# A change to a kernel

A Trainium2 kernel in raw Bass. Each change is traced through the code before it is run; then its result is given, and at the end why.

## The inputs

From the reference program:

~~~python
D_MODEL = 1024
BATCH = 1
SEQ = 256
DEPTH = 2
CHUNK = 64
Q_BLOCK = 2 * CHUNK
N_META = 16
HEAD_DIM = 64
ATT_W = D_MODEL // 2
ATT_HEADS = ATT_W // HEAD_DIM
CONV_W = D_MODEL // 4
CONV_K = 31
POOL_W = D_MODEL // 4
POOL_WINDOWS = (2, 4, 8, 16)
POOL_GROUPS = len(POOL_WINDOWS)
POOL_GROUP_W = POOL_W // POOL_GROUPS
N_BRANCH = 3
IN_W = 3 * ATT_W + ATT_HEADS + 2 * CONV_W + POOL_W + N_BRANCH * D_MODEL
D_FF = ((8 * D_MODEL // 3 + 127) // 128) * 128
N_EXPERTS = 8
TOP_K = 2
D_FF_EXPERT = 7 * D_MODEL // 2
N_DENSE = (DEPTH + 1) // 2
N_MOE = DEPTH // 2
NEG_INF = -1e30
kernel_name = "hybrid_fox_conformer_pool_moe_trunk"
_drawn_inputs = setup_inputs
def setup_inputs(seed: int = 0) -> dict:
    key = jax.random.key(seed)
    ks = iter(jax.random.split(key, 32))
    nrm = lambda shape, s: jax.random.normal(next(ks), shape, jnp.float32) * s
    gain = lambda shape: 1.0 + nrm(shape, 0.02)
    return {
        "x": nrm((BATCH, SEQ, D_MODEL), 1.0),
        "meta": nrm((N_META, D_MODEL), 1.0),
        "norm_mix": gain((DEPTH, D_MODEL)),
        "w_in": nrm((DEPTH, D_MODEL, IN_W), D_MODEL ** -0.5),
        "b_in": nrm((DEPTH, IN_W), 0.02),
        "q_norm": gain((DEPTH, HEAD_DIM)),
        "k_norm": gain((DEPTH, HEAD_DIM)),
        "w_attn_o": nrm((DEPTH, ATT_W, D_MODEL), ATT_W ** -0.5),
        "conv_w": nrm((DEPTH, CONV_K, CONV_W), CONV_K ** -0.5),
        "conv_b": nrm((DEPTH, CONV_W), 0.02),
        "conv_ln_g": gain((DEPTH, CONV_W)),
        "conv_ln_b": nrm((DEPTH, CONV_W), 0.02),
        "w_conv_o": nrm((DEPTH, CONV_W, D_MODEL), CONV_W ** -0.5),
        "pool_w": nrm((DEPTH, POOL_GROUPS, POOL_GROUP_W, POOL_GROUP_W), POOL_GROUP_W ** -0.5),
        "pool_scale": gain((DEPTH, POOL_W)),
        "w_pool_o": nrm((DEPTH, POOL_W, D_MODEL), POOL_W ** -0.5),
        "w_out": nrm((DEPTH, D_MODEL, D_MODEL), D_MODEL ** -0.5),
        "norm_ffn": gain((DEPTH, D_MODEL)),
        "w_ff_gate": nrm((N_DENSE, D_MODEL, D_FF), D_MODEL ** -0.5),
        "w_ff_up": nrm((N_DENSE, D_MODEL, D_FF), D_MODEL ** -0.5),
        "w_ff_down": nrm((N_DENSE, D_FF, D_MODEL), D_FF ** -0.5),
        "w_router": nrm((N_MOE, D_MODEL, N_EXPERTS), D_MODEL ** -0.5),
        "b_router": nrm((N_MOE, N_EXPERTS), 0.01),
        "w_e_gate": nrm((N_MOE, N_EXPERTS, D_MODEL, D_FF_EXPERT), D_MODEL ** -0.5),
        "w_e_up": nrm((N_MOE, N_EXPERTS, D_MODEL, D_FF_EXPERT), D_MODEL ** -0.5),
        "w_e_down": nrm((N_MOE, N_EXPERTS, D_FF_EXPERT, D_MODEL), D_FF_EXPERT ** -0.5),
    }
def setup_inputs(seed=0):
    import zlib
    import numpy as np
    out = dict(_drawn_inputs(seed))
    spreads = {}
    factors = {'q_norm': 4.259,
     'k_norm': 3.847,
     'pool_scale': 2.718,
     'conv_b': 3.209,
     'conv_ln_g': 3.131,
     'conv_ln_b': 4.129,
     'b_router': 2.857}
    for name, (base, spread) in spreads.items():
        noise = np.random.default_rng([zlib.crc32(name.encode()), seed]).standard_normal(out[name].shape)
        drawn = base * np.exp(spread * noise) if base else spread * noise
        out[name] = __import__('jax').numpy.asarray(drawn.astype(out[name].dtype))
    for name, factor in factors.items():
        out[name] = (out[name] * factor).astype(out[name].dtype)
    return out
~~~

## The kernel

This version passes the check below. Parts that the changes do not touch are left out, as marked.

~~~python
from contextlib import ExitStack
import numpy as np
import concourse.bass as bass
from concourse import mybir
ALU = mybir.AluOpType
ACT = mybir.ActivationFunctionType
F32 = mybir.dt.float32
F32R = mybir.dt.float32r
I32 = mybir.dt.int32
U32 = mybir.dt.uint32
AX_X = mybir.AxisListType.X
P = 128
BANK = 512
BANKS = 8
def trunk_program(nc, x, meta, norm_mix, w_in, b_in, q_norm, k_norm, w_attn_o, conv_w, conv_b, conv_ln_g,
                  conv_ln_b, w_conv_o, pool_w, pool_scale, w_pool_o, w_out, norm_ffn, w_ff_gate, w_ff_up,
                  w_ff_down, w_router, b_router, w_e_gate, w_e_up, w_e_down, out):
    _, SEQ, D = x.shape
    META = meta.shape[0]
    DEPTH, _, IN_W = w_in.shape
    HD = q_norm.shape[1]
    ATT_W = w_attn_o.shape[1]
    HEADS = ATT_W // HD
    TAPS, CONV_W = conv_w.shape[1:]
    GROUPS, GW = pool_w.shape[1:3]
    POOL_W = GROUPS * GW
    D_FF = w_ff_gate.shape[2]
    EXPERTS, D_FE = w_e_gate.shape[1], w_e_gate.shape[3]
    L = META + SEQ
    assert DEPTH == 2 and SEQ == 2 * P and META == 16 and 2 * HD == P and 2 * GW == P
    KD = D // P
    QT = ATT_W // P
    CT = CONV_W // P
    PT_ = POOL_W // P
    GT = 3 * KD
    FT = D_FF // P
# ... lines 37 to 45 left out
    TOK = [(0, META), (META, P), (META + P, P)]
    S_COL = {2: (0, L), 1: (L, META + P), 0: (L + META + P, META)}
    SW = L + META + P + META
# ... lines 49 to 59 left out
        for i, part in enumerate("qkv"):
# ... lines 61 to 76 left out
    RING = 3
# ... lines 78 to 85 left out
    ESEQ += [("d", FB - 1, h) for h in range(2)]
    EB = len(ESEQ)
    epos = {b: n for n, b in enumerate(ESEQ)}
    assert EB % RAW == 0 and EB % SPLIT == 0
# ... lines 90 to 111 stand in the diff
            order += [("gate", l, GATES_H + 2 * h + 1), ("pt", l, h), ("ptm", l, h)]
        order += [("yc", l, d) for d in range(KD)] + [("pv", l, HEADS - 1)]
        order += [("yp", l, d) for d in range(KD)] + [("ya", l, d) for d in range(KD)]
# ... lines 115 to 122 stand in the diff
    NU = len(order)
    F_PG, F_T, F_O = 2, 3, 3 + FB
    EF = F_O + 4
    U_PG, U_H, U_T, U_O = 2, 3, 4, 3 + 2 * FB
    EU = U_O + 4
    ctx = ExitStack()
    with ctx:
# ... lines 130 to 133 left out
        psum = [ctx.enter_context(nc.psum_tensor(f"bank{i}", [P, BANK], F32)) for i in range(BANKS)]
# ... lines 135 to 137 left out
        ident = sb("ident", [P, P])
        ones = sb("ones", [P, P])
        mean_ones = sb("mean_ones", [P, P])
        head_ones = sb("head_ones", [P, P])
        tri = sb("tri", [P, 3, L])
# ... lines 143 to 150 left out
        pw = sb("pw", [P, DEPTH, PT_, P])
# ... lines 152 to 158 left out
        ls = sb("ls", [P, 3 * HEADS])
        ftok = sb("ftok", [P, 3 * HEADS])
        frow = sb("frow", [HEADS, L])
# ... lines 162 to 180 left out
        def at(plan, name, shape, dt=F32, over=None):
# ... lines 182 to 187 left out
        top["mixers"] = top["ffn"] = base + 4 * RING * HB
        gates = at("mixers", "gates", [P, 3, KD, L])
        qkT = at("mixers", "qkT", [P, 2 * QT, L])
        fbm = at("mixers", "fbm", [P, HEADS, SW])
        mT = qkT
# ... lines 193 to 198 stand in the diff
        assert top["ffn"] <= top["mixers"]
        hn_hi = at("mixers", "hn_hi", [P, KD, L], F32R)
        hn_lo = at("mixers", "hn_lo", [P, KD, L], F32R)
        m_hi, m_lo = hn_hi, hn_lo
        vT = at("mixers", "vT", [P, QT, L])
# ... lines 204 to 216 left out
        hid = at("mixers", "hidden", [P, CT, L], over="cy")
# ... lines 218 to 227 left out
        rms = at("mixers", "rms", [P, 2, L])
        rstd = at("mixers", "rstd", [P, 2, L])
        silu = at("mixers", "silu", [P, 2, L])
# ... lines 231 to 252 left out
        s_par = [sem(f"params_loaded{l}") for l in range(DEPTH)]
# ... lines 254 to 256 left out
        block_high = sem("block_high_part")
        block_low = sem("block_low_part")
# ... lines 259 to 265 left out
        hid_high = sem("hidden_high_part")
        hid_ready = sem("hidden_ready")
        landed = [sem(f"expert_block_landed{i}") for i in range(RAW)]
        psum_ready = sem("psum_ready")
# ... lines 270 to 275 left out
        pool_step = sem("pool_step")
# ... lines 277 to 288 left out
        qk_sq = sem("qk_sq")
        qk_root = sem("qk_root")
        qk_ready = sem("qk_ready")
        fg_log = sem("forget_log")
        ls_ready = sem("log_sigmoid_ready")
# ... lines 294 to 300 left out
        silu_ready = sem("silu_ready")
# ... lines 302 to 311 left out
        sel_ready = sem("selection_ready")
        e_full = sem("expert_unit_ready")
        e_taken = sem("expert_units_taken")
        hi_ready = sem("high_part_ready")
# ... lines 316 to 322 stand in the diff
            def __init__(self, make):
                self.make, self.n = make, 0
            def before(self, name):
                while self.n < NB and splittable(self.n) < (unit[name] if name else NU):
                    self.make(self.n)
                    self.n += 1
# ... lines 329 to 332 left out
        def block_parts(name):
            n = index[name]
            _, _, k, c = blocks[n]
            return [w[:, n % SPLIT, 0:k * c].rearrange("p (k n) -> p k n", k=k) for w in (w_hi, w_lo)]
        C_MIX, C_FFN = 0, KD
        C_Q = 2 * KD
        C_K = C_Q + QT
        C_V = C_K + QT
# ... lines 341 to 350 left out
        def pcol(l, c):
            return par[:, 2 * l, c:c + 1]
# ... lines 353 to 364 left out
        for i in range(FT // 2):
            last_unit["ff_gate", i] = ("ffg", 2 * i + 1)
            last_unit["ff_up", i] = ("ffu", 2 * i + 1)
        KB = (FT + 3) // 4
        for half in range(2):
            last_unit["ff_down", half, KB - 1] = ("ffd", 4 * half + 3)
            for k in range(KB - 1):
# ... lines 372 to 378 stand in the diff
            return unit[last_unit[name]]
        def wait_used(eng, n):
            name = blocks[n][0]
            if name in down_used_at:
                eng.wait_ge(down_used, down_used_at[name])
            else:
                eng.wait_ge(psum_ready, unit[last_unit[name]] + 1)
        def free_unit(eng, name):
            n = unit[name]
            if n >= BANKS:
                eng.wait_ge(taken, n - BANKS + 1)
            return psum[n % BANKS]
        def ready_unit(eng, name):
            eng.wait_ge(psum_ready, unit[name] + 1)
            return psum[unit[name] % BANKS]
        def wait_taken(eng, name):
            eng.wait_ge(taken, unit[name] + 1)
# ... lines 396 to 411 left out
        class Steps:
            def __init__(self, eng, semaphore):
                self.eng, self.semaphore, self.n = eng, semaphore, 0
# ... lines 415 to 418 left out
            def settle(self, n=None):
                self.eng.wait_ge(self.semaphore, self.n if n is None else n)
        def load_params(eng, l):
            r = rows[:, 2 * l, :]
            for at, src in ((C_MIX, norm_mix[l]), (C_FFN, norm_ffn[l]), (C_Q, b_in[l, 0:COL_F]),
                            (C_CONV, b_in[l, COL_CONV:IN_W]), (C_CB, conv_b[l]), (C_LG, conv_ln_g[l]),
                            (C_LB, conv_ln_b[l]), (C_PS, pool_scale[l])):
# ... lines 426 to 440 stand in the diff
            sp.dma_start(xload, x[0].rearrange("(j p) n -> p j n", p=P)).then_inc(s_x, 16)
            sp.dma_start(mload, meta).then_inc(s_x, 16)
            for n, (name, src, k, cols_) in enumerate(blocks):
                if n >= RING:
# ... lines 445 to 450 stand in the diff
                    sp.dma_start(wr[:, :, :], w_router[0].rearrange("(k p) n -> p k n", p=P)).then_inc(s_par[1], 16)
                    sp.dma_start(br_bc[:, :], b_router.broadcast_to([P, EXPERTS])).then_inc(s_par[1], 16)
            def expert_block(e, b):
                kind, i, h = ESEQ[b]
                if kind == "d":
                    r = (2 * i + h) * 2 * P
                    src = w_e_down[0][bass.ds(e, 1), r:r + 2 * P, :].rearrange("a (k p) n -> p (a k) n", p=P)
                else:
                    w, r = (w_e_gate if kind == "g" else w_e_up), h * D // 2
                    src = w[0][bass.ds(e, 1), r:r + D // 2, i * BANK:(i + 1) * BANK].rearrange("a (k p) n -> p (a k) n", p=P)
                dst = raw[:, b % RAW, :].rearrange("p (k n) -> p k n", k=2 if kind == "d" else 4)
                sp.dma_start(dst, src).then_inc(landed[b % RAW], 16)
            for b in range(RAW):
                if b < RING:
                    sp.wait_ge(block_low, max(n for n in range(NB) if n % RING == b) + 1)
                elif b == RING:
                    sp.wait_ge(psum_ready, unit["out", DEPTH - 1, 0] + 1)
# ... lines 468 to 490 left out
        def _(pool):
# ... lines 492 to 506 left out
            def low_part(n):
                pool.wait_ge(block_high, n + 1)
                pool.tensor_tensor(block_shape(w_lo, n % SPLIT, n), block_shape(raw, n % RING, n),
                                   block_shape(w_hi, n % SPLIT, n).bitcast(F32), ALU.subtract).then_inc(block_low, 1)
            split = Splitter(low_part)
            for l in range(DEPTH):
                if l > 0:
                    split.before(("norm", l))
                    pool.wait_ge(psum_ready, unit["norm", l] + 1)
                steps.did(pool.memset(psa[:, :, 0:PAD_P], 0.0))
                steps.did(pool.memset(psb[:, :, 0:PAD_P], 0.0))
                split.before(("pool", l, PT_ - 1))
                wait_taken(pool, ("pool", l, PT_ - 1))
                def shifted(dst, src, n, tiles):
# ... lines 521 to 530 stand in the diff
                    steps.settle()
                    steps.did(pool.tensor_scalar(poolo[b:b + GW, c, PAD_P:], total[b:b + GW, c, 2 * PAD_P:], 1.0 / w, None, ALU.mult))
                    if l == 0 and g == 0:
# ... lines 534 to 539 stand in the diff
                split.before(("fbc", l, HEADS - 1))
                wait_taken(pool, ("fbc", l, HEADS - 1))
                steps.did(pool.tensor_copy(fbm[:, :, S_COL[1][0]:S_COL[1][0] + S_COL[1][1]], fbm[:, :, 0:S_COL[1][1]]))
                steps.settle()
                steps.did(pool.tensor_copy(fbm[0:META, :, S_COL[0][0]:S_COL[0][0] + META], fbm[0:META, :, 0:META]))
# ... lines 545 to 554 left out
        def _(pe):
            def need(name):
                pe.wait_ge(block_low, index[name] + 1)
            def project(name, w, c0, rhs, kts, t0=0):
                bank = free_unit(pe, name)
                for kt in range(kts):
                    x_h, x_l = rhs(kt)
                    for n, (w_part, x) in enumerate(((w[0], x_h), (w[0], x_l), (w[1], x_h))):
                        mm = nc.tensor.matmul(bank[:, t0:L], w_part[:, kt, c0:c0 + P], x, start=(kt == 0 and n == 0), stop=(kt == kts - 1 and n == 2))
                mm.then_inc(psum_ready, 1)
            def projects(part, l, first, last, rhs, t0=0):
                for i in range(first, last):
                    if i % 2 == 0:
                        need((part, l, i // 2))
                    project((part, l, i), block_parts((part, l, i // 2)), i % 2 * P, rhs[0] if i == first else rhs[1], KD, t0)
            def norm_sum(name, k):
                bank = free_unit(pe, name)
                for kt in range(KD):
                    pe.wait_ge(sq_ready, k * KD + kt + 1)
                    mm = nc.tensor.matmul(bank[:, 0:L], ones[:, :], sq[:, kt, :], start=(kt == 0), stop=(kt == KD - 1))
# ... lines 575 to 578 left out
            for kt in range(KD):
# ... lines 580 to 584 left out
                tr.then_inc(psum_ready, 1)
            def turn_params(l):
                pe.wait_ge(s_par[l], 16 * N_PAR[l])
                for n, height in ((2 * l, NA), (2 * l + 1, NT)):
                    bank = free_unit(pe, ("param", n))
                    nc.tensor.transpose(bank[:, 0:height], rows[0:height, n, :], ident[0:height, 0:height]).then_inc(psum_ready, 1)
            for l in range(DEPTH):
# ... lines 592 to 595 left out
                def normed(kt):
                    return hn_hi[:, kt, :], hn_lo[:, kt, :]
                def wait_normed(kt):
                    pe.wait_ge(hn_ready, 2 * l * KD + kt + 1)
                    return normed(kt)
                projects("conv", l, 0, 2 * CT, (wait_normed, normed))
# ... lines 602 to 607 stand in the diff
                    mm = nc.tensor.matmul(bank[:, 0:L], mean_ones[:, :], cy[:, c, :], start=(c == 0), stop=(c == CT - 1))
# ... lines 609 to 615 stand in the diff
                    mm = nc.tensor.matmul(bank[:, 0:L], mean_ones[:, :], csq[:, c, :], start=(c == 0), stop=(c == CT - 1))
                mm.then_inc(psum_ready, 1)
                for c in range(PT_):
# ... lines 619 to 628 stand in the diff
                        mm = nc.tensor.matmul(bank[0:n, j * HEADS:(j + 1) * HEADS], hn[:, kt, a:a + n], wf[:, l, kt, :],
                                              start=(kt == 0), stop=(kt == KD - 1))
                mm.then_inc(psum_ready, 1)
                for j, (a, n) in enumerate(TOK):
                    bank = free_unit(pe, ("vtok", l, j))
                    wait_taken(pe, ("v", l, QT - 1))
                    for i in range(QT):
                        tr = nc.tensor.transpose(bank[0:n, i * P:(i + 1) * P], vT[:, i, a:a + n], ident[:, :])
                    tr.then_inc(psum_ready, 1)
# ... lines 638 to 667 stand in the diff
                    if h == 0:
                        pe.wait_ge(qk_ready, (l + 1) * 2 * QT)
                    for j in score_tiles(l):
                        a, n = TOK[j]
                        c0, keys = S_COL[j]
                        mm = nc.tensor.matmul(bank[0:n, c0:c0 + keys], qkT[b:b + HD, i, a:a + n], qkT[b:b + HD, QT + i, 0:keys],
                                              start=True, stop=True)
                    mm.then_inc(psum_ready, 1)
                def turn_probs(h):
# ... lines 677 to 682 left out
                    nc.tensor.transpose(bank[:, 2 * P:3 * P], s[:, c2 + META + P:c2 + L], ident[:, :]).then_inc(psum_ready, 1)
# ... lines 684 to 722 left out
                    return mixed(kt)
                projects("out", l, 0, KD, (wait_mixed, mixed), t0)
                if l == 0:
                    norm_sum(("norm", "ffn"), 1)
# ... lines 727 to 737 stand in the diff
                            need(("ff_down", half, k))
                            w = block_parts(("ff_down", half, k))
                            ks = min(4, FT - 4 * k)
                            for d in range(4):
                                if k == 0:
                                    banks.append(free_unit(pe, ("ffd", 4 * half + d)))
                                for kt in range(ks):
# ... lines 745 to 747 left out
                                    for n, (w_part, x) in enumerate(((w[0], hid_hi), (w[0], hid_lo), (w[1], hid_hi))):
                                        mm = nc.tensor.matmul(banks[d][:, 0:L], w_part[:, kt, d * P:(d + 1) * P], x[:, f, :],
                                                              start=(f == 0 and n == 0), stop=(f == FT - 1 and n == 2))
                                if k == KB - 1:
                                    mm.then_inc(psum_ready, 1)
# ... lines 753 to 765 left out
            for j in range(2):
                a = TOK[j + 1][0]
                for kt in range(KD):
                    mm = nc.tensor.matmul(bank[:, j * EXPERTS:(j + 1) * EXPERTS], hT[:, kt, a:a + P], wrg[:, kt, :],
# ... lines 770 to 773 left out
            for c, terms in enumerate((((strict, 0),), ((ones[:, :], 0), (strict, 1)), ((ones[:, :], 0), (ones[:, :], 1)))):
                if c == 2:
                    mm.then_inc(split_used, SPLIT)
                for n, (lhs, j) in enumerate(terms):
                    mm = nc.tensor.matmul(bank[:, c * EXPERTS:(c + 1) * EXPERTS], lhs, mask[:, j, 0:EXPERTS],
# ... lines 779 to 784 left out
            def split_matmuls(bank, terms, w_h, w_l, first, last):
                n, total = 0, 3 * len(terms)
                for which in range(2):
                    for x_h, x_l, k, c in terms:
                        for lhs in ((x_h, x_l), (x_h,))[which]:
                            w = (w_h, w_l)[which]
                            mm = nc.tensor.matmul(bank[:, :], lhs, w[:, k, c:c + BANK], start=(first and n == 0), stop=(last and n == total - 1))
                            n += 1
                return mm
            with pe.Fori(0, jobs) as job:
# ... lines 795 to 798 left out
                for u in range(2):
                    bank = psum[4 + u]
                    for d in range(4):
                        kt = 4 * u + d
                        for j in range(2):
                            mm = nc.tensor.matmul(bank[:, d * P:(d + 1) * P], xs[:, j, kt * P:(kt + 1) * P],
# ... lines 805 to 820 left out
                def down(i):
                    wait_etaken(pe, job, U_T + 2 * i)
                    for h in range(2):
                        b = epos["d", i, h]
                        block_split(b)
                        for half in range(2):
                            terms = [(act_hi[:, f * P:(f + 1) * P], act_lo[:, f * P:(f + 1) * P], f - 2 * h, half * BANK)
                                     for f in range(2 * h, 2 * h + 2)]
                            mm = split_matmuls(psum[6 + half], terms, weight_rows(w_hi, b), weight_rows(w_lo, b),
# ... lines 830 to 847 left out
                        wait_etaken(pe, job, U_O + u - 2)
                    nc.tensor.matmul(psum[4 + u % 2][:, :], pgT[:, j * P:(j + 1) * P], ytok[:, half * BANK:(half + 1) * BANK],
                                     start=True, stop=True).then_inc(e_full, 1)
        @block.scalar
# ... lines 852 to 858 stand in the diff
                    wait_used(act_e, n - SPLIT)
                a_(block_shape(w_hi, n % SPLIT, n), block_shape(raw, n % RING, n), ACT.Copy).then_inc(block_high, 1)
            split = Splitter(high_part)
            def high_normed(n):
                for kt in range(KD):
                    act_e.wait_ge(hn_raw, n * KD + kt + 1)
                    a_(hn_hi[:, kt, :], hn[:, kt, :], ACT.Copy).then_inc(hn_high, 1)
            def root(n):
                split.before((("norm", 0), ("norm", "ffn"), ("norm", 1))[n])
                wait_taken(act_e, (("norm", 0), ("norm", "ffn"), ("norm", 1))[n])
                a_(rms[:, 0, :], rms[:, 0, :], ACT.Sqrt).then_inc(root_ready, 1)
            def squares(n):
                for kt in range(KD):
                    split.before(residual(n, kt))
                    wait_taken(act_e, residual(n, kt))
                    a_(sq[:, kt, :], hT[:, kt, :], ACT.Square).then_inc(sq_ready, 1)
            for l in range(DEPTH):
# ... lines 876 to 879 left out
                for c in range(CT):
                    split.before(("conv", l, CT + c))
                    wait_taken(act_e, ("conv", l, CT + c))
                    a_(conv_in[:, CT + c, :], conv_in[:, CT + c, :], ACT.Sigmoid).then_inc(glu_gate, 1)
# ... lines 884 to 890 stand in the diff
                    a_(csq[:, c, :], cy[:, c, :], ACT.Square).then_inc(centred_sq, 1)
                split.before(("var", l))
                wait_taken(act_e, ("var", l))
                a_(rms[:, 1, :], rms[:, 1, :], ACT.Sqrt).then_inc(ln_root, 1)
                for c in range(CT):
# ... lines 896 to 905 stand in the diff
                steps.settle()
# ... lines 907 to 912 stand in the diff
                    bank = ready_unit(act_e, ("pv", l, h))
                    a_(att_hi[b:b + HD, h // 2, t0:], bank[b:b + HD, t0:L], ACT.Copy).then_inc(att_high, 1)
                for h in range(HEADS):
                    s = sc[:, h % 2, :]
                    split.before(("s", l, h))
                    for n, j in enumerate(score_tiles(l)):
                        m, (c0, keys) = TOK[j][1], S_COL[j]
                        act_e.wait_ge(max_ready, scored(l, h, n) + 1)
                        a_(s[0:m, c0:c0 + keys], s[0:m, c0:c0 + keys], ACT.Exp, bias=nmax[0:m, h % 2, j:j + 1],
                           accum_out=rsum[0:m, h % 2, j:j + 1]).then_inc(exp_ready, 1)
                    act_e.wait_ge(rinv_ready, l * HEADS + h + 1)
# ... lines 924 to 930 left out
                wait_taken(act_e, ("gate", l, GT - 1))
                for b in (1, 2, 0):
                    for d in range(0, KD, 4):
                        g = gates[:, b, d:d + 4, t0:]
                        a_(g, g, ACT.Sigmoid).then_inc(gate_ready, 1)
                high_values(HEADS - 1)
                for d in range(KD):
                    split.before(("ya", l, d))
                    act_e.wait_ge(m_raw, l * KD + d + 1)
                    a_(m_hi[:, d, t0:], mT[:, d, t0:], ACT.Copy).then_inc(m_high, 1)
                if l == 0:
# ... lines 942 to 956 stand in the diff
                if j > 0:
                    act_e.wait_ge(ss_ready, j)
                a_(tok_sq, hacc[:, j, :], ACT.Square, accum_out=ss[:, j:j + 1]).then_inc(ss_ready, 1)
            act_e.wait_ge(sms_ready, 1)
            a_(srt[:, :], sms[:, :], ACT.Sqrt).then_inc(srt_ready, 1)
            act_e.wait_ge(gap_ready, 1)
            a_(pexp[:, :], gap[:, :], ACT.Exp).then_inc(pexp_ready, 1)
            act_e.wait_ge(routed, 3)
            jobs = act_e.value_load(n_jobs[0:1, 0:1], min_val=EXPERTS, max_val=MAX_JOBS)
            with act_e.Fori(0, jobs) as job:
                split = [0]
                def high_parts(upto):
                    for b in range(split[0], min(upto + 1, EB)):
                        act_e.wait_ge(landed[b % RAW], job * (16 * (EB // RAW)) + 16 * (b // RAW + 1))
                        wait_split_used(act_e, job, b - SPLIT)
                        a_(w_hi[:, b % SPLIT, :], raw[:, b % RAW, :], ACT.Copy).then_inc(hi_ready, 1)
# ... lines 973 to 992 left out
        def _(dve):
# ... lines 994 to 996 left out
            def frees(name, instruction, count=1):
                assert unit[name] == freed[0], (name, freed[0])
                freed[0] += count
                instruction.then_inc(taken, count)
# ... lines 1001 to 1024 left out
                    frees(("param", n), v.tensor_copy(par[:, n, 0:height], bank[:, 0:height]))
# ... lines 1026 to 1042 left out
            for l in range(DEPTH):
# ... lines 1044 to 1067 left out
                                ins.then_inc(conv_done, 1)
                per = -(-TAPS // (2 * QT - 1))
                for i in range(2 * QT):
                    name = ("qk"[i // QT], l, i % QT)
# ... lines 1072 to 1086 stand in the diff
                steps.did(v.reciprocal(rstd[:, 1, :], rms[:, 1, :]))
                steps.settle()
                for c in range(CT):
                    v.scalar_tensor_tensor(cy[:, c, :], cy[:, c, :], pcol(l, C_LG + c), rstd[:, 1, :], ALU.mult, ALU.mult).then_inc(ln_scaled, 1)
# ... lines 1091 to 1095 left out
                for c in range(PT_):
                    v.tensor_tensor(pool_lo[:, c, :], poolo[:, c, :], pool_hi[:, c, :].bitcast(F32), ALU.subtract).then_inc(pool_split, 1)
                for c in range(CT):
                    dve.wait_ge(conv_act, 2 * (l * CT + c + 1))
# ... lines 1100 to 1106 stand in the diff
                    steps.did(v.reciprocal(rstd[:, i % 2, :], silu[:, i % 2, :]))
                    steps.settle()
                    v.scalar_tensor_tensor(qkT[:, i, :], qkT[:, i, :], qgain[:, i // QT:i // QT + 1], rstd[:, i % 2, :],
                                           ALU.mult, ALU.mult).then_inc(qk_ready, 1)
                def take_gate(g):
                    bank = ready_unit(dve, ("gate", l, g))
                    frees(("gate", l, g), v.tensor_scalar(gates[:, g // KD, g % KD, t0:], bank[:, t0:L], pcol(l, C_GATE + g), None, ALU.add))
# ... lines 1114 to 1116 left out
                frees(("fg", l), v.tensor_tensor(fg[:, 2 * HEADS:], bank[:, 2 * HEADS:3 * HEADS], bf_bc[:, l, :], ALU.add))
                for j, (_, n) in enumerate(TOK):
                    bank = ready_unit(dve, ("vtok", l, j))
                    if j == 0:
                        dve.wait_ge(pool_mix, (l + 1) * PT_)
# ... lines 1122 to 1146 stand in the diff
                for h in range(HEADS):
                    bank = ready_unit(dve, ("s", l, h))
                    tiles = score_tiles(l)
                    for j in tiles:
                        m, (c0, keys) = TOK[j][1], S_COL[j]
# ... lines 1152 to 1185 left out
                for d in range(KD):
                    gated("ya", 0, 2, d)
                    wait_taken(dve, ("ya", l, d))
                    v.tensor_tensor(mT[:, d, t0:], gates[:, 0, d, t0:], gates[:, 1, d, t0:], ALU.add).then_inc(m_raw, 1)
# ... lines 1190 to 1192 left out
                for d in range(KD):
                    bank = ready_unit(dve, ("out", l, d))
                    frees(("out", l, d), v.tensor_tensor(hT[:, d, t0:], bank[:, t0:L], hT[:, d, t0:], ALU.add))
                if l == 0:
                    norm(("norm", "ffn"), 1, 0, C_FFN)
                    def low_hidden(f):
# ... lines 1199 to 1211 stand in the diff
                        frees(("ffd", d), v.tensor_tensor(hT[:, d, :], bank[:, 0:L], hT[:, d, :], ALU.add))
            steps.did(v.tensor_tensor(wrg[:, :, :], wr[:, :, :],
                                      par[:, 2 * (DEPTH - 1), C_FFN:C_FFN + KD].unsqueeze(2).broadcast_to([P, KD, EXPERTS]), ALU.mult))
            v.tensor_copy(lg[:, :, :], pos[:, :, 0:8]).then_inc(wrg_ready, 1)
# ... lines 1216 to 1222 left out
            v.tensor_scalar(sms[:, :], ss[:, :], 1.0 / D, EPS_RMS, ALU.mult, ALU.add).then_inc(sms_ready, 1)
# ... lines 1224 to 1291 left out
            with dve.Fori(0, jobs) as job:
                split = [0]
# ... lines 1294 to 1321 left out
                part = dve.value_load(job_table[0:1, 1, bass.ds(job + 1, 1)], min_val=0, max_val=1)
# ... lines 1323 to 1343 left out
~~~

## The check

Each version is built for the chip and then run in the instruction-level simulator with its race detector on. The run must end, and the outputs must be finite and agree with the reference within bounds. A version can fail by a data race, a semaphore race, a deadlock, NaN or inf, wrong values, a read of memory that it has not written, or a refusal by the build. The simulator fills memory that was never written with NaN and refuses most reads of bytes that still belong to an earlier tile.

## Change 1, to the kernel above

~~~diff
--- before.py
+++ after.py
@@ -90,22 +90,23 @@
     MAX_JOBS = EXPERTS + 2 * SEQ // (P + 1)
     TABLE = MAX_JOBS + 1
     order = []
-    GATES_F, GATES_H = 5, GT - 2 * HEADS
+    GATES_F, GATES_H = 2, GT - 2 * HEADS
+    QK_AFTER = [(0, 1), (2,), (3,), (4,), (5,), (6,), (7,), ()]
+    assert 2 * QT == 8 == GATES_H
     for kt in range(KD):
         order.append(("x", kt))
     for l in range(DEPTH):
         order += [("norm", l)] + ([("param", 0), ("param", 1)] if l == 0 else [])
         order += [("conv", l, i) for i in range(2 * CT)] + [("pool", l, i) for i in range(PT_)]
         order += [("q", l, i) for i in range(QT)] + [("k", l, i) for i in range(QT)]
-        order += [("mean", l)] + ([("param", 2), ("param", 3)] if l == 0 else [])
-        order += [("v", l, i) for i in range(QT)]
+        order += [("v", l, 0), ("mean", l)] + ([("param", 2), ("param", 3)] if l == 0 else [])
+        order += [("v", l, i) for i in range(1, QT)]
         order += [("var", l)] + [("mix", l, i) for i in range(PT_)]
-        order += [("qk_ms", l, i) for i in range(2 * QT)]
         order += [("fg", l)] + [("vtok", l, j) for j in range(3)]
-        order += [("gate", l, g) for g in range(GATES_F)]
-        order += [("ftok", l), ("frow", l)] + [("gate", l, GATES_F)]
-        order += [("fbc", l, h) for h in range(HEADS)]
-        order += [("gate", l, g) for g in range(GATES_F + 1, GATES_H)]
+        for g in range(GATES_H):
+            order += [("gate", l, g)] + [("qk_ms", l, i) for i in QK_AFTER[g]]
+            order += [("ftok", l), ("frow", l)] if g == GATES_F else []
+            order += [("fbc", l, h) for h in range(HEADS)] if g == GATES_F + 1 else []
         for h in range(HEADS):
             order += [("s", l, h), ("gate", l, GATES_H + 2 * h)]
             order += [("pv", l, h - 1)] if h else []
@@ -115,8 +116,8 @@
         order += [("out", l, d) for d in range(KD)]
         if l == 0:
             order += [("norm", "ffn")]
-            for f in range(FT):
-                order += [("ffg", f), ("ffu", f)]
+            for f in range(0, FT, 2):
+                order += [("ffg", f), ("ffg", f + 1), ("ffu", f), ("ffu", f + 1)]
             order += [("ffd", d) for d in range(KD)]
     order += [("htok", n) for n in range(4)] + [("logit",), ("pos",)]
     unit = {name: n for n, name in enumerate(order)}
@@ -193,6 +194,7 @@
         hn = at("mixers", "hn", [P, KD, L], over="gates")
         load_at = at("mixers", "loaded", [P, 3 * D], over="fbm")
         xload = load_at[:, 0:2 * D].rearrange("p (j n) -> p j n", j=2)
+        qk_squares = gates[:, 2, :, :]
         mload = load_at[0:META, 2 * D:3 * D]
         hid_hi = at("ffn", "hid_hi", [P, FT, L], F32R)
         hid_lo = at("ffn", "hid_lo", [P, FT, L], F32R)
@@ -316,7 +318,7 @@
         lo_ready = sem("low_part_ready")
         split_used = sem("split_block_used")
         e_scalar = sem("expert_scalar_step")
-        N_PAR = [15 + 4, 15 + 4 + 2]
+        N_PAR = [15, 15 + 2]
         def tokens_of(l):
             return 0 if l == 0 else META
         class Splitter:
@@ -372,7 +374,7 @@
                 down_used_at["ff_down", half, k] = half * (KB - 1) + k + 1
         def splittable(n):
             if n < SPLIT:
-                return unit["x", KD - 1] + 0.5
+                return unit["x", (KD // 2, KD - 1, KD - 1)[n]] + 0.5
             name = blocks[n - SPLIT][0]
             if name in down_used_at:
                 return unit["ffd", 4 * name[1]] - 1 + (name[2] + 1) / (KB + 1)
@@ -426,15 +428,14 @@
                 v = src.rearrange("(r p) -> r p", p=P)
                 eng.dma_start(r[at:at + v.shape[0], :], v).then_inc(s_par[l], 16)
             for at, src in ((C_QN, q_norm), (C_KN, k_norm)):
-                for b in range(2):
-                    eng.dma_start(r[at:at + 1, b * HD:(b + 1) * HD], src[l:l + 1, :]).then_inc(s_par[l], 16)
+                eng.dma_start(r[at:at + 1, :].rearrange("o (b n) -> o b n", b=2), src[l:l + 1, :].unsqueeze(1).broadcast_to([1, 2, HD])).then_inc(s_par[l], 16)
             eng.dma_start(rows[0:NT, 2 * l + 1, :], conv_w[l].rearrange("k (c p) -> (k c) p", p=P)).then_inc(s_par[l], 16)
             eng.dma_start(bf_bc[:, l, :], b_in[l:l + 1, COL_F:COL_CONV].broadcast_to([P, HEADS])).then_inc(s_par[l], 16)
             eng.dma_start(wf[:, l], w_in[l][:, COL_F:COL_CONV].rearrange("(k p) n -> p k n", p=P)).then_inc(s_par[l], 16)
             eng.wait_ge(pw_zeroed, 1)
-            for g in range(GROUPS):
-                b = GW * (g % 2)
-                eng.dma_start(pw[b:b + GW, l, g // 2, b:b + GW], pool_w[l, g]).then_inc(s_par[l], 16)
+            for odd in range(2):
+                b = GW * odd
+                eng.dma_start(pw[b:b + GW, l, :, b:b + GW], pool_w[l].rearrange("(c h) i j -> h i c j", h=2)[odd]).then_inc(s_par[l], 16)
         block = ctx.enter_context(nc.Block())
         @block.sync
         def _(sp):
@@ -445,6 +446,8 @@
                     sp.wait_ge(block_low, n - RING + 1)
                 dst = block_shape(raw, n % RING, n).rearrange("p (k n) -> p k n", k=k)
                 sp.dma_start(dst, src).then_inc(slot_full[n % RING], 16)
+                if n == RING - 1:
+                    load_params(sp, 0)
                 if n == 2 * RING:
                     for l in range(1, DEPTH):
                         load_params(sp, l)
@@ -521,10 +524,13 @@
                     steps.settle()
                     steps.did(pool.tensor_tensor(dst[:, tiles, PAD_P:], src[:, tiles, PAD_P:],
                                                  src[:, tiles, PAD_P - n:PAD_P + L - n], ALU.add))
+                split.before(("q", l, 0))
                 shifted(psa, ppad, 1, slice(0, 2))
                 shifted(psb, psa, 2, slice(0, 2))
+                split.before(("q", l, 2))
                 shifted(psa, psb, 4, slice(1, 2))
                 shifted(psb, psa, 8, slice(1, 2))
+                split.before(("k", l, 0))
                 for g in range(GROUPS):
                     b, c, w = GW * (g % 2), g // 2, 2 ** (g + 1)
                     total = (psa, psb)[g % 2]
@@ -534,6 +540,8 @@
                         pool.wait_ge(rcnt_ready, 1)
                     steps.did(pool.tensor_tensor(poolo[b:b + GW, c, 0:PAD_P], total[b:b + GW, c, PAD_P:2 * PAD_P],
                                                  rcnt[b:b + GW, c, :], ALU.mult))
+                    if g % 2:
+                        split.before((("k", l, 2), ("v", l, 0))[g // 2])
                 steps.settle()
                 for c in range(PT_):
                     pool.tensor_tensor(poolo[:, c, :], poolo[:, c, :], ppad[:, c, PAD_P:], ALU.subtract).then_inc(pool_mix, 1)
@@ -602,6 +610,7 @@
                 projects("pool", l, 0, PT_, (normed, normed))
                 for part in "qk":
                     projects(part, l, 0, QT, (normed, normed))
+                projects("v", l, 0, 1, (normed, normed))
                 bank = free_unit(pe, ("mean", l))
                 for c in range(CT):
                     pe.wait_ge(conv_done, l * CT + c + 1)
@@ -609,7 +618,7 @@
                 mm.then_inc(psum_ready, 1)
                 if l == 0:
                     turn_params(1)
-                projects("v", l, 0, QT, (normed, normed))
+                projects("v", l, 1, QT, (normed, normed))
                 bank = free_unit(pe, ("var", l))
                 for c in range(CT):
                     pe.wait_ge(centred_sq, l * CT + c + 1)
@@ -619,10 +628,6 @@
                     bank = free_unit(pe, ("mix", l, c))
                     pe.wait_ge(pool_mix, l * PT_ + c + 1)
                     nc.tensor.matmul(bank[:, 0:L], pw[:, l, c, :], poolo[:, c, :], start=True, stop=True).then_inc(psum_ready, 1)
-                for i in range(2 * QT):
-                    bank = free_unit(pe, ("qk_ms", l, i))
-                    pe.wait_ge(qk_sq, l * 2 * QT + i + 1)
-                    nc.tensor.matmul(bank[:, 0:L], head_ones[:, :], fbm[:, i, 0:L], start=True, stop=True).then_inc(psum_ready, 1)
                 bank = free_unit(pe, ("fg", l))
                 for j, (a, n) in enumerate(TOK):
                     for kt in range(KD):
@@ -638,30 +643,33 @@
                 def gate_tile(g):
                     rhs = lambda kt: (hn_hi[:, kt, t0:], hn_lo[:, kt, t0:])
                     projects("gate", l, g, g + 1, (rhs, rhs), t0)
-                for g in range(GATES_F):
+                for g in range(GATES_H):
                     gate_tile(g)
-                pe.wait_ge(ls_ready, l + 1)
-                bank = free_unit(pe, ("ftok", l))
-                for j, (a, n) in enumerate(TOK):
-                    for i in range(j + 1):
-                        m = TOK[i][1]
-                        mm = nc.tensor.matmul(bank[0:n, j * HEADS:(j + 1) * HEADS], tri[0:m, i, a:a + n],
-                                              ls[0:m, i * HEADS:(i + 1) * HEADS], start=(i == 0), stop=(i == j))
-                mm.then_inc(psum_ready, 1)
-                bank = free_unit(pe, ("frow", l))
-                for i, (a, n) in enumerate(TOK):
-                    mm = nc.tensor.matmul(bank[0:HEADS, 0:L], ls[0:n, i * HEADS:(i + 1) * HEADS], tri[0:n, i, :],
-                                          start=(i == 0), stop=(i == 2))
-                mm.then_inc(psum_ready, 1)
-                gate_tile(GATES_F)
-                for h in range(HEADS):
-                    bank = free_unit(pe, ("fbc", l, h))
-                    if h == 0:
-                        wait_taken(pe, ("frow", l))
-                    nc.tensor.matmul(bank[:, 0:L], ident[0:HEADS, h:h + 1].broadcast_to([HEADS, P]), frow[:, :],
-                                     start=True, stop=True).then_inc(psum_ready, 1)
-                for g in range(GATES_F + 1, GATES_H):
-                    gate_tile(g)
+                    for i in QK_AFTER[g]:
+                        bank = free_unit(pe, ("qk_ms", l, i))
+                        pe.wait_ge(qk_sq, l * 2 * QT + i + 1)
+                        nc.tensor.matmul(bank[:, 0:L], head_ones[:, :], qk_squares[:, i, :], start=True, stop=True).then_inc(psum_ready, 1)
+                    if g == GATES_F:
+                        pe.wait_ge(ls_ready, l + 1)
+                        bank = free_unit(pe, ("ftok", l))
+                        for j, (a, n) in enumerate(TOK):
+                            for i in range(j + 1):
+                                m = TOK[i][1]
+                                mm = nc.tensor.matmul(bank[0:n, j * HEADS:(j + 1) * HEADS], tri[0:m, i, a:a + n],
+                                                      ls[0:m, i * HEADS:(i + 1) * HEADS], start=(i == 0), stop=(i == j))
+                        mm.then_inc(psum_ready, 1)
+                        bank = free_unit(pe, ("frow", l))
+                        for i, (a, n) in enumerate(TOK):
+                            mm = nc.tensor.matmul(bank[0:HEADS, 0:L], ls[0:n, i * HEADS:(i + 1) * HEADS], tri[0:n, i, :],
+                                                  start=(i == 0), stop=(i == 2))
+                        mm.then_inc(psum_ready, 1)
+                    if g == GATES_F + 1:
+                        for h in range(HEADS):
+                            bank = free_unit(pe, ("fbc", l, h))
+                            if h == 0:
+                                wait_taken(pe, ("frow", l))
+                            nc.tensor.matmul(bank[:, 0:L], ident[0:HEADS, h:h + 1].broadcast_to([HEADS, P]), frow[:, :],
+                                             start=True, stop=True).then_inc(psum_ready, 1)
                 def scores(h):
                     b, i = HD * (h % 2), h // 2
                     bank = free_unit(pe, ("s", l, h))
@@ -727,11 +735,11 @@
                     def ffn_normed(kt):
                         pe.wait_ge(hn_ready, KD + kt + 1)
                         return normed(kt)
-                    for f in range(FT):
+                    for i in range(FT // 2):
                         for part, name in (("ff_gate", "ffg"), ("ff_up", "ffu")):
-                            if f % 2 == 0:
-                                need((part, f // 2))
-                            project((name, f), block_parts((part, f // 2)), f % 2 * P, ffn_normed if f == 0 else normed, KD)
+                            need((part, i))
+                            for f in (2 * i, 2 * i + 1):
+                                project((name, f), block_parts((part, i)), f % 2 * P, ffn_normed if (name, f) == ("ffg", 0) else normed, KD)
                     for half in range(2):
                         banks = []
                         for k in range(KB):
@@ -852,7 +860,6 @@
         def _(act_e):
             a_ = nc.scalar.activation
             steps = Steps(act_e, act_step)
-            load_params(act_e, 0)
             def high_part(n):
                 act_e.wait_ge(slot_full[n % RING], 16 * (n // RING + 1))
                 if n >= SPLIT:
@@ -884,7 +891,7 @@
                 for i in range(2 * QT):
                     split.before(("qk"[i // QT], l, i % QT))
                     wait_taken(act_e, ("qk"[i // QT], l, i % QT))
-                    a_(fbm[:, i, 0:L], qkT[:, i, :], ACT.Square).then_inc(qk_sq, 1)
+                    a_(qk_squares[:, i, :], qkT[:, i, :], ACT.Square).then_inc(qk_sq, 1)
                 split.before(("mean", l))
                 wait_taken(act_e, ("mean", l))
                 for c in range(CT):
@@ -896,10 +903,6 @@
                     act_e.wait_ge(ln_scaled, l * CT + c + 1)
                     for dst in (conv_hi, csq):
                         a_(dst[:, c, :], cy[:, c, :], ACT.Silu, bias=pcol(l, C_LB + c)).then_inc(conv_act, 1)
-                for i in range(2 * QT):
-                    split.before(("qk_ms", l, i))
-                    wait_taken(act_e, ("qk_ms", l, i))
-                    a_(silu[:, i % 2, :], rms[:, i % 2, :], ACT.Sqrt).then_inc(qk_root, 1)
                 split.before(("fg", l))
                 wait_taken(act_e, ("fg", l))
                 steps.did(a_(fga[:, :], fg[:, :], ACT.Abs))
@@ -907,6 +910,10 @@
                 steps.did(a_(fge[:, :], fga[:, :], ACT.Exp, scale=-1.0))
                 steps.settle()
                 a_(fgl[:, :], fge[:, :], ACT.Ln, bias=ones[:, 0:1]).then_inc(fg_log, 1)
+                for i in range(2 * QT):
+                    split.before(("qk_ms", l, i))
+                    wait_taken(act_e, ("qk_ms", l, i))
+                    a_(silu[:, i % 2, :], rms[:, i % 2, :], ACT.Sqrt).then_inc(qk_root, 1)
                 def high_values(h):
                     b = HD * (h % 2)
                     split.before(("pv", l, h))
@@ -942,15 +949,17 @@
                     squares(1)
                     root(1)
                     high_normed(1)
-                    for f in range(FT):
-                        split.before(("ffg", f))
-                        bank = ready_unit(act_e, ("ffg", f))
-                        if f >= 2:
-                            wait_taken(act_e, ("ffu", f - 2))
-                        a_(silu[:, f % 2, :], bank[:, 0:L], ACT.Silu).then_inc(silu_ready, 1)
-                        split.before(("ffu", f))
-                        wait_taken(act_e, ("ffu", f))
-                        a_(hid_hi[:, f, :], hid[:, f % 2, :], ACT.Copy).then_inc(hid_high, 1)
+                    for i in range(FT // 2):
+                        for f in (2 * i, 2 * i + 1):
+                            split.before(("ffg", f))
+                            bank = ready_unit(act_e, ("ffg", f))
+                            if f >= 2:
+                                wait_taken(act_e, ("ffu", f - 2))
+                            a_(silu[:, f % 2, :], bank[:, 0:L], ACT.Silu).then_inc(silu_ready, 1)
+                        for f in (2 * i, 2 * i + 1):
+                            split.before(("ffu", f))
+                            wait_taken(act_e, ("ffu", f))
+                            a_(hid_hi[:, f, :], hid[:, f % 2, :], ACT.Copy).then_inc(hid_high, 1)
             split.before(None)
             for j in range(2):
                 wait_taken(act_e, ("htok", 2 * j + 1))
@@ -1072,15 +1081,18 @@
                     bank = ready_unit(dve, name)
                     frees(name, v.tensor_scalar(qkT[:, i, :], bank[:, 0:L], pcol(l, C_Q + i), None, ALU.add))
                     taps(i * per, per)
+                def take_v(i):
+                    bank = ready_unit(dve, ("v", l, i))
+                    frees(("v", l, i), v.tensor_scalar(vT[:, i, :], bank[:, 0:L], pcol(l, C_V + i), None, ALU.add))
+                take_v(0)
                 bank = ready_unit(dve, ("mean", l))
                 dve.wait_ge(conv_done, (l + 1) * CT)
                 v.tensor_tensor(cy[:, 0, :], cy[:, 0, :], bank[:, 0:L], ALU.subtract)
                 frees(("mean", l), v.tensor_tensor(cy[:, 1, :], cy[:, 1, :], bank[:, 0:L], ALU.subtract))
                 if l == 0:
                     take_params(1)
-                for i in range(QT):
-                    bank = ready_unit(dve, ("v", l, i))
-                    frees(("v", l, i), v.tensor_scalar(vT[:, i, :], bank[:, 0:L], pcol(l, C_V + i), None, ALU.add))
+                for i in range(1, QT):
+                    take_v(i)
                 bank = ready_unit(dve, ("var", l))
                 frees(("var", l), v.tensor_scalar(rms[:, 1, :], bank[:, 0:L], EPS_LN, None, ALU.add))
                 dve.wait_ge(ln_root, l + 1)
@@ -1100,7 +1112,7 @@
                     v.tensor_tensor(conv_lo[:, c, :], csq[:, c, :], conv_hi[:, c, :].bitcast(F32), ALU.subtract).then_inc(conv_split, 1)
                 steps.did(v.tensor_scalar(qgain[:, 0:1], pcol(l, C_QN), float(HD) ** -0.5, None, ALU.mult))
                 steps.did(v.tensor_copy(qgain[:, 1:2], pcol(l, C_KN)))
-                for i in range(2 * QT):
+                def norm_qk(i):
                     bank = ready_unit(dve, ("qk_ms", l, i))
                     frees(("qk_ms", l, i), v.tensor_scalar(rms[:, i % 2, :], bank[:, 0:L], 1.0 / HD, EPS_RMS, ALU.mult, ALU.add))
                     dve.wait_ge(qk_root, l * 2 * QT + i + 1)
@@ -1122,25 +1134,26 @@
                     frees(("vtok", l, j), v.tensor_copy(vtok[0:n, j, :], bank[0:n, 0:ATT_W]))
                 dve.wait_ge(fg_log, l + 1)
                 v.scalar_tensor_tensor(ls[:, :], fg[:, :], 0.0, fgl[:, :], ALU.min, ALU.subtract).then_inc(ls_ready, 1)
-                for g in range(GATES_F):
-                    take_gate(g)
-                bank = ready_unit(dve, ("ftok", l))
-                v.tensor_copy(ftok[0:META, 0:HEADS], bank[0:META, 0:HEADS])
-                frees(("ftok", l), v.tensor_copy(ftok[:, HEADS:], bank[:, HEADS:3 * HEADS]))
-                bank = ready_unit(dve, ("frow", l))
-                frees(("frow", l), v.tensor_copy(frow[:, :], bank[0:HEADS, 0:L]))
-                take_gate(GATES_F)
-                for h in range(HEADS):
-                    bank = ready_unit(dve, ("fbc", l, h))
-                    frees(("fbc", l, h), v.tensor_copy(fbm[:, h, 0:L], bank[:, 0:L]))
                 def take_values(h):
                     b = HD * (h % 2)
                     bank = ready_unit(dve, ("pv", l, h))
                     dve.wait_ge(att_high, l * HEADS + h + 1)
                     frees(("pv", l, h), v.tensor_tensor(att_lo[b:b + HD, h // 2, t0:], bank[b:b + HD, t0:L],
                                                         att_hi[b:b + HD, h // 2, t0:].bitcast(F32), ALU.subtract))
-                for g in range(GATES_F + 1, GATES_H):
+                for g in range(GATES_H):
                     take_gate(g)
+                    for i in QK_AFTER[g]:
+                        norm_qk(i)
+                    if g == GATES_F:
+                        bank = ready_unit(dve, ("ftok", l))
+                        v.tensor_copy(ftok[0:META, 0:HEADS], bank[0:META, 0:HEADS])
+                        frees(("ftok", l), v.tensor_copy(ftok[:, HEADS:], bank[:, HEADS:3 * HEADS]))
+                        bank = ready_unit(dve, ("frow", l))
+                        frees(("frow", l), v.tensor_copy(frow[:, :], bank[0:HEADS, 0:L]))
+                    if g == GATES_F + 1:
+                        for h in range(HEADS):
+                            bank = ready_unit(dve, ("fbc", l, h))
+                            frees(("fbc", l, h), v.tensor_copy(fbm[:, h, 0:L], bank[:, 0:L]))
                 dve.wait_ge(fbm_ready, (l + 1) * 3)
                 dve.wait_ge(conv_split, (l + 1) * CT)
                 dve.wait_ge(pool_split, (l + 1) * PT_)
@@ -1199,13 +1212,14 @@
                         dve.wait_ge(hid_high, f + 1)
                         v.tensor_tensor(hid_lo[:, f, :], hid[:, f % 2, :], hid_hi[:, f, :].bitcast(F32), ALU.subtract).then_inc(hid_ready, 1)
                     for f in range(FT):
-                        dve.wait_ge(silu_ready, f + 1)
+                        dve.wait_ge(silu_ready, (f // 2 + 1) * 2)
                         bank = ready_unit(dve, ("ffu", f))
                         if f > 0:
                             low_hidden(f - 1)
                         if f > 1:
                             dve.wait_ge(hid_ready, f - 1)
-                        frees(("ffg", f), v.tensor_tensor(hid[:, f % 2, :], bank[:, 0:L], silu[:, f % 2, :], ALU.mult), 2)
+                        frees(("ffg", f) if f % 2 == 0 else ("ffu", f),
+                              v.tensor_tensor(hid[:, f % 2, :], bank[:, 0:L], silu[:, f % 2, :], ALU.mult), 3 if f % 2 == 0 else 1)
                     low_hidden(FT - 1)
                     for d in range(KD):
                         bank = ready_unit(dve, ("ffd", d))
~~~

### Trace

1. Hunks in order.
- `order`: `GATES_F` 5→2; `QK_AFTER`; ("v",l,0) before "mean"; qk_ms, ftok, frow, fbc interleaved with gates 0..7.
- FFN order becomes ffg f, ffg f+1, ffu f, ffu f+1.
- `qk_squares = gates[:, 2, :, :]`.
- `N_PAR` [15, 17] on `s_par`.
- `splittable(0)` earlier.
- `load_params`: broadcast DMA for q/k norm; two `pw` DMAs.
- `load_params(sp, 0)` at n == 2.
- Pool: extra `split.before` calls.
- PE: v split; qk_ms moved, reading `qk_squares`; gate loop; FFN loop.
- ACT: `load_params` removed; Square to `qk_squares`; qk Sqrt after the forget chain; FFN pairs.
- DVE: `take_v`, `norm_qk`, gate loop, FFN `silu_ready` wait and `frees` counts.

2. `N_PAR`. Eight row DMAs, two norm DMAs, three (conv_w, bf_bc, wf), two pw: 15; layer 1 adds wr and br_bc: 17. The old count was 8+4+3+4 = 19 = 15+4. Both agree.

3. New DMAs. The norm destination [1,2,64] names each element once; the source repeats, which the Trainium skill, DMA: Bandwidth & Descriptors, allows. For pw, group g = 2c+h, so `[odd]` gives (i, c, j) into `pw[b:b+GW, l, c, b:b+GW]`, the old mapping g//2 = c, g%2 = odd. SP waits `pw_zeroed` after blocks 0..2 are issued; the lines that raise it are left out. SP reaches the n=3 wait on `block_low` only after the parameters are issued, so `turn_params(0)` can proceed.

4. `qk_squares` bytes. KD = 8, shape [P, 8, L], matching 2*QT = 8 tiles of L = 272. `hn` lies over `gates` with size KD*L, which is branch 0 if `at` places it at the start; the body of `at` is left out. Branch 2 starts at 2*8*272 elements, clear of it. DVE writes branch 2 at gates 16..23, after the qk_ms units: `ready_unit(dve, ("gate", l, 16))` follows all qk_ms matmuls on `psum_ready`. In layer 1, ACT's Square overwrites branch 2 after `wait_taken(("q",1,0))`, a DVE increment issued long after the layer-0 `gated` reads. The Square writes all L columns, so no unwritten read.

5. `take_gate(0)` writes branch 0 over `hn`; PE's fg matmuls read `hn` before gate 0 in PE order, and `ready_unit` on gate 0 covers that.

6. qk_ms chain. Order: gate0, qk0, qk1, gate1, qk2, gate2, qk3, ftok, frow, gate3, qk4, fbc0..7, gate4, qk5, gate5, qk6, gate6, qk7, gate7. PE, DVE and `order` agree, so the `frees` assertion holds. DVE `norm_qk(i)` waits `qk_root` i+1; ACT runs `split.before(("qk_ms",l,i))`, then waits taken of qk_ms i. Splits before that point need units used before qk_ms i, which PE completes with earlier blocks. Is a gate block needed by PE held behind ACT's wait on qk_ms i? Gate g+1 needs block (g+1)//2, splittable once the block SPLIT earlier is used. With SPLIT = 3 (the three-entry tuple), gate block 1 depends on a v block, long done. Gate block 3 (gates 6,7) depends on block 0, last unit gate1, split before qk2. Pool splits before ("fbc",l,7) everything splittable up to gate3, and gates 4..7 use blocks 2, 3, covered. No cycle.

7. Slots `rms`, `silu`, `rstd` [i%2]. DVE writes rms slot for i+2 after its `qk_root` wait for i+1, so ACT's read i is done. ACT writes silu slot i+2 after taken of qk_ms i+2, later than the settled reciprocal i. Same chain as before. ACT's fg chain raises `fg_log` before the Sqrts, and DVE waits `fg_log` before gate 0: consistent. fbm is no longer shared with the squares.

8. v split. `projects("v", l, 1, QT)` skips `need` at i=1; block 0 was awaited at i=0. Its last unit ("v",l,1) keeps it unsplit over until used. Closed.

9. Pool splits. `split.before(("q",l,0))` and the later calls only make splits earlier; each low part waits `block_high`, which ACT gives before the same named units. ACT's split before ("k",l,3) precedes ("v",l,0) by one unit; a block with splittable equal to unit(k3) is made by ACT at `split.before(("mean", l))`, reached after taken of k3, which needs no `pool_mix`. Taken of k3 depends on k blocks the pool has split by ("k",l,2). No deadlock shows. `splittable(0)` at x4+0.5 puts the first high part earlier; it waits only `slot_full`.

10. FFN frees. Base u = unit(ffg0). f=0: `frees(("ffg",0), …, 3)` releases ffg0, ffg1, ffu0; f=1: unit(ffu1) = u+3 equals `freed`, count 1. FT = 2816/128 = 22, even. Releasing ffg1's bank requires ACT's Silu of f=1 done: `silu_ready` ≥ 2 at f=0. Closed. Last pair f=20, 21 waits 22.

11. ACT silu slot reuse. Silu f=2 waits taken(ffu0) = u+3, given by DVE mult f=0, which read silu0. Silu f=3 waits taken(ffu1) = u+4, given by mult f=1. Closed. `hid_hi` f=0 waits u+3, f=1 waits u+4: after each hid write.

12. FFN deadlock? DVE f=1 runs `low_hidden(0)`, waiting `hid_high` 1; ACT gives it after Silu 0, 1 and taken(ffu0). Met. DVE f=2 waits `silu_ready` 4: ACT has done hid_hi 0, 1 then Silu 2, 3. Then `low_hidden(1)`, `hid_ready` ≥ 1 covers the read of hid slot 0, which implies `hid_high` 1. Closed. Splits: gate block i is used at unit u+4i+1, up block at u+4i+3. With SPLIT 3 and alternating blocks, gate i+1 follows up i−1, split before ffg 2i; up i+1 follows gate i, used at u+4i+1, split at `before(("ffu",2i))`; PE needs it at u+4i+6. In Pool's FFN splits each low part needs only `block_high`.

13. FFN bank collision. ACT reads ffg banks, DVE reads ffu banks, distinct units; PE's reuse waits taken n−7. The Trainium skill, PSUM — Partial Sum Buffer, forbids two engines on one bank at once; none occurs.

14. Weighing. No certain fault appears. The riskiest access is `qk_squares` over `gates` branch 2, closed by `ready_unit(dve, ("gate", l, g))` after the qk_ms matmuls and by `wait_taken(act_e, …q…)`; next is the three-unit release, closed by `silu_ready` at `(f // 2 + 1) * 2`. Remaining risk lies in left-out overlays and scheduling. The forecast is a pass.

Verdict before the run: it passes the check (chance of passing: 72 in 100).

### Result

The version failed with a data race.

~~~text
RaceCondition: Serialization hazard (Pool instruction with Q7 core 0 reading SBUF partitions 64-79 then Pool instruction with Q7 core 4 reading SBUF partitions 64-79): the earlier instruction is Pool instruction #35 and engine Pool is only synchronized with Pool instructions through #33 when the current instruction issues; two Q7 cores both reading, or both writing, the same 16 SBUF partitions at the same time can corrupt data and hang the Pool engine (seen on trn2 hardware). Make the Pool engine wait for the earlier instruction's completion before it issues the current one.
Earlier instruction:
I-884 :  PL TensorTensor out=[dt.float32@poolo_70_set+34816:[[544, 64], [1, 16]]] in=[dt.float32@psb_64_set+36880:[[576, 64], [1, 16]], dt.float32@rcnt_set+2048:[[32, 64], [1, 16]]] op=AluOpType.mult  update:S[pool_step]++1
Current instruction:
I-886 :  PL TensorTensor wait:S[block_high_part]>=9 out=[dt.float32r@w_lo_set+4096:[[6144, 128], [1, 2048]]] in=[dt.float32@raw_49_set+4096:[[14336, 128], [1, 2048]], dt.float32@w_hi_set+4096:[[6144, 128], [1, 2048]]] op=AluOpType.subtract  update:S[block_low_part]++1
~~~

## Trying a fix

The message names two Pool reads of partitions 64-79. The earlier, I-884 (#35), multiplies `total[b:b + GW, ...]` by `rcnt` with b = 64, which is g = 1. Its cores count from partition 64, so core 0 reads 64-79. The current one, I-886, is `low_part(8)` (`block_high` >= 9) on 128 partitions from 0, so core 4 reads 64-79. Pool is synchronized only through #33. Before the change, a `steps.settle()` always followed this product before any full-width instruction. The added `if g % 2:` / `split.before(...)` puts a low part between product and settle. A repair can wait for the product's `pool_step` before that split. Both odd groups, g = 1 and g = 3, start at 64 and need it; one settle inside the `if` serves both and keeps the early splits.

~~~diff
--- before.py
+++ after.py
@@ -542,4 +542,5 @@
                                                  rcnt[b:b + GW, c, :], ALU.mult))
                     if g % 2:
+                        steps.settle()
                         split.before((("k", l, 2), ("v", l, 0))[g // 2])
                 steps.settle()
~~~

The wait covers both products of an odd group before a low part issues. In the other direction, g = 2 starts at partition 0 and matches the low part's cores, and the settle opening g = 3 follows g = 2, hence the low parts too. The splits added earlier stand among instructions on all partitions. The wait counts only issued steps, so it adds no deadlock. Left-out overlays beside `qk_squares` and the FFN order, not yet shown to run, remain the risk. Chance of passing: 77 in 100.

The patched version passed the check.

The pass bears out the cause and cures the fault: each low part inserted after an odd group now waits for that group's product. The reverse order holds too, since g = 2 completes behind the low parts on every core. Not every earlier split stands among instructions on all partitions, as was said before the run: the one before ("k", l, 0) is followed by g = 0, on partitions 0-63. It is safe because g = 0 starts at partition 0, where its cores match those of the low parts, and the settle opening g = 1 follows it. Given up is the overlap of that product with the first low part. The splits at ("k", l, 2) and ("v", l, 0) stay. The patched version was not run on a chip.

## Why change 1 failed

The rule comes from the message: two Q7 cores may not both read, or both write, the same 16 partitions at once, though the tensors differ. The Trainium skill, GPSIMD Engine Reference, adds that consecutive Pool instructions are no barrier between cores. On trn2 such a meeting has been seen to corrupt data and hang the engine; whether it happens depends on timing, and this version was not run on a chip.

The trace in hindsight. Step 9 went wrong: "the later calls only make splits earlier; each low part waits `block_high`". It tested the new Pool splits for deadlock only and assumed that a `low_part` inserted into the Pool stream needs no ordering against its neighbours there. `block_high` is raised by ACT and says nothing about Pool's own earlier instruction. Step 14 placed the remaining risk in "left-out overlays and scheduling", but the deciding lines, `b = GW * (g % 2)` and the new `split.before`, were printed. The counts in steps 2, 4 and 10 hold on recount.

To carry over. When a change inserts a Pool instruction between existing ones, compare the start partitions and ranges of its operands with those of its neighbours on the Pool queue. Where different cores would both read, or both write, the same 16 partitions, as when a 128-partition instruction and one that starts at partition 64 follow each other in either order, check that the later one is ordered after the earlier one's completion, even if they share no tensor.
